# Start of the trunk: squares of the first norm split between ScalarE and VectorE, weight loads and matmul groups reordered, TensorE warm-up added

A Trainium2 kernel in raw Bass, reviewed for correctness before it was run.

## The reference

~~~python
import math
import jax
import jax.numpy as jnp
from jax import lax
import numpy as np
D_MODEL = 1024
BATCH = 1
SEQ = 1024
DEPTH = 2
N_META = 16
HEAD_DIM = 128
HA = 4
HB = 4
DA = HA * HEAD_DIM
DB = HB * HEAD_DIM
CONV_WIDTH = 4
CHUNK = 64
Q_BLOCK = 128
W_IN_COLS = 4 * DA + 2 * HA + 3 * DB
SSM_WIDTH = D_MODEL
GROUP = 16
N_GROUPS = SSM_WIDTH // GROUP
STATE = 64
D_FF = int(math.ceil(8 * D_MODEL / 3 / 256)) * 256
N_EVEN = (DEPTH + 1) // 2
N_ODD = DEPTH // 2
EPS = 1e-6
kernel_name = "hybrid_deltanet_stickbreak_s5_trunk"
def rms_norm(x, w):
    xf = x.astype(jnp.float32)
    y = xf * lax.rsqrt(jnp.mean(xf * xf, axis=-1, keepdims=True) + EPS)
    return (y * w.astype(jnp.float32)).astype(x.dtype)
def gated_rms_norm(o, z, w):
    of = o.astype(jnp.float32)
    y = of * lax.rsqrt(jnp.mean(of * of, axis=-1, keepdims=True) + EPS) * w.astype(jnp.float32)
    return (y * jax.nn.silu(z.astype(jnp.float32))).astype(z.dtype)
def l2_normalize(t):
    return t * lax.rsqrt(jnp.sum(t * t, axis=-1, keepdims=True) + EPS)
def pad_seq(t, front, back):
    return jnp.pad(t, [(0, 0), (front, back)] + [(0, 0)] * (t.ndim - 2))
def causal_depthwise_conv(x, w):
    k_len = w.shape[0]
    return lax.conv_general_dilated(
        x, w[:, None, :], window_strides=(1,), padding=[(k_len - 1, 0)],
        dimension_numbers=("NWC", "WIO", "NWC"), feature_group_count=x.shape[-1])
def gated_delta_rule_chunked(q, k, v, g, beta):
    bsz, seq_len, n_h, dk = q.shape
    dv = v.shape[-1]
    n_chunks = seq_len // CHUNK
    def chunks(t):
        t = t.reshape((bsz, n_chunks, CHUNK, n_h) + t.shape[3:])
        return jnp.moveaxis(jnp.moveaxis(t, 1, 0), 3, 2)
    qc, kc, vc, gc, bc = chunks(q), chunks(k), chunks(v), chunks(g), chunks(beta)
    G = jnp.cumsum(gc, axis=-1)
    incl = jnp.tril(jnp.ones((CHUNK, CHUNK), dtype=bool))
    strict = jnp.tril(jnp.ones((CHUNK, CHUNK), dtype=bool), -1)
    diff = G[..., :, None] - G[..., None, :]
    decay = jnp.where(incl, jnp.exp(jnp.where(incl, diff, 0.0)), 0.0)
    kb = kc * bc[..., None]
    lower = jnp.where(strict, jnp.einsum("nbhid,nbhjd->nbhij", kb, kc) * decay, 0.0)
    eye = jnp.eye(CHUNK, dtype=lower.dtype)
    rhs = jnp.concatenate([vc * bc[..., None], kb * jnp.exp(G)[..., None]], axis=-1)
    sol = lax.linalg.triangular_solve(lower + eye, rhs, left_side=True, lower=True,
                                      unit_diagonal=True)
    u_c, w_c = sol[..., :dv], sol[..., dv:]
    qk = jnp.where(incl, jnp.einsum("nbhid,nbhjd->nbhij", qc, kc) * decay, 0.0)
    q_dec = qc * jnp.exp(G)[..., None]
    k_dec = kc * jnp.exp(G[..., -1:] - G)[..., None]
    g_last = jnp.exp(G[..., -1])
    def step(S, xs):
        qk_n, qd_n, kd_n, u_n, w_n, gl_n = xs
        v_new = u_n - jnp.einsum("bhck,bhkv->bhcv", w_n, S)
        o = jnp.einsum("bhck,bhkv->bhcv", qd_n, S) + jnp.einsum("bhij,bhjv->bhiv", qk_n, v_new)
        S = S * gl_n[..., None, None] + jnp.einsum("bhck,bhcv->bhkv", kd_n, v_new)
        return S, o
    S0 = jnp.zeros((bsz, n_h, dk, dv), dtype=qc.dtype)
    _, o = lax.scan(step, S0, (qk, q_dec, k_dec, u_c, w_c, g_last))
    o = jnp.moveaxis(jnp.moveaxis(o, 2, 3), 0, 1)
    return o.reshape(bsz, seq_len, n_h, dv)
def stick_breaking_attention(q, k, v):
    bsz, seq_len, n_h, dh = q.shape
    n_blocks = -(-seq_len // Q_BLOCK)
    lp = n_blocks * Q_BLOCK
    q, k, v = pad_seq(q, 0, lp - seq_len), pad_seq(k, 0, lp - seq_len), pad_seq(v, 0, lp - seq_len)
    scale = dh ** -0.5
    key_pos = jnp.arange(lp)
    def block(start):
        qb = lax.dynamic_slice_in_dim(q, start, Q_BLOCK, axis=1)
        z = jnp.einsum("bqhd,bkhd->bhqk", qb, k, preferred_element_type=jnp.float32) * scale
        causal = key_pos[None, :] < (start + jnp.arange(Q_BLOCK))[:, None]
        log_1m = jnp.where(causal, jax.nn.log_sigmoid(-z), 0.0)
        csum = jnp.cumsum(log_1m, axis=-1)
        log_w = jax.nn.log_sigmoid(z) + (csum[..., -1:] - csum)
        w = jnp.where(causal, jnp.exp(log_w), 0.0)
        return jnp.einsum("bhqk,bkhd->bqhd", w.astype(v.dtype), v)
    out = lax.map(block, jnp.arange(n_blocks) * Q_BLOCK)
    out = jnp.moveaxis(out, 0, 1).reshape(bsz, lp, n_h, dh)
    return out[:, :seq_len]
def deltanet_stickbreak_mixer(u, w_in, conv_w, a_log, dt_bias, out_norm, w_out):
    bsz, seq_len, _ = u.shape
    proj = u @ w_in
    qkv_a, z_a, b_a, a_a, qkv_b = jnp.split(
        proj, [3 * DA, 4 * DA, 4 * DA + HA, 4 * DA + 2 * HA], axis=-1)
    qkv_a = jax.nn.silu(causal_depthwise_conv(qkv_a, conv_w)).astype(jnp.float32)
    q_a, k_a, v_a = (t.reshape(bsz, seq_len, HA, HEAD_DIM) for t in jnp.split(qkv_a, 3, axis=-1))
    q_a = l2_normalize(q_a) * HEAD_DIM ** -0.5
    k_a = l2_normalize(k_a)
    beta = jax.nn.sigmoid(b_a.astype(jnp.float32))
    g = -jnp.exp(a_log.astype(jnp.float32)) * jax.nn.softplus(
        a_a.astype(jnp.float32) + dt_bias.astype(jnp.float32))
    front = CHUNK - N_META
    back = (-(seq_len + front)) % CHUNK
    o_a = gated_delta_rule_chunked(pad_seq(q_a, front, back), pad_seq(k_a, front, back),
                                   pad_seq(v_a, front, back), pad_seq(g, front, back),
                                   pad_seq(beta, front, back))[:, front:front + seq_len]
    o_a = gated_rms_norm(o_a, z_a.reshape(bsz, seq_len, HA, HEAD_DIM), out_norm)
    q_b, k_b, v_b = (t.reshape(bsz, seq_len, HB, HEAD_DIM) for t in jnp.split(qkv_b, 3, axis=-1))
    o_b = stick_breaking_attention(q_b, k_b, v_b)
    o = jnp.concatenate([o_a.reshape(bsz, seq_len, DA), o_b.reshape(bsz, seq_len, DB)], axis=-1)
    return o @ w_out
def s5_mixer(u, w_in, lam_re, lam_im, log_step, b_re, b_im, c_re, c_im, d_skip, w_glu):
    bsz, seq_len, _ = u.shape
    h = (u @ w_in).astype(jnp.float32)
    hg = h.reshape(bsz, seq_len, N_GROUPS, GROUP)
    lam_re = lam_re.astype(jnp.float32)
    lam_im = lam_im.astype(jnp.float32)
    dt = jnp.exp(log_step.astype(jnp.float32))[:, None]
    mag = jnp.exp(lam_re * dt)
    a_re = mag * jnp.cos(lam_im * dt)
    a_im = mag * jnp.sin(lam_im * dt)
    den = lam_re * lam_re + lam_im * lam_im
    f_re = ((a_re - 1.0) * lam_re + a_im * lam_im) / den
    f_im = (a_im * lam_re - (a_re - 1.0) * lam_im) / den
    b_re = b_re.astype(jnp.float32)
    b_im = b_im.astype(jnp.float32)
    bb_re = f_re[..., None] * b_re - f_im[..., None] * b_im
    bb_im = f_re[..., None] * b_im + f_im[..., None] * b_re
    bu_re = jnp.einsum("gpc,blgc->lbgp", bb_re, hg)
    bu_im = jnp.einsum("gpc,blgc->lbgp", bb_im, hg)
    a_re_l = jnp.broadcast_to(a_re, (seq_len, 1, N_GROUPS, STATE))
    a_im_l = jnp.broadcast_to(a_im, (seq_len, 1, N_GROUPS, STATE))
    def combine(e1, e2):
        ar1, ai1, br1, bi1 = e1
        ar2, ai2, br2, bi2 = e2
        return (ar1 * ar2 - ai1 * ai2, ar1 * ai2 + ai1 * ar2,
                ar2 * br1 - ai2 * bi1 + br2, ar2 * bi1 + ai2 * br1 + bi2)
    _, _, x_re, x_im = lax.associative_scan(combine, (a_re_l, a_im_l, bu_re, bu_im), axis=0)
    y = (jnp.einsum("gcp,lbgp->blgc", c_re.astype(jnp.float32), x_re)
         - jnp.einsum("gcp,lbgp->blgc", c_im.astype(jnp.float32), x_im))
    y = y.reshape(bsz, seq_len, SSM_WIDTH) + d_skip.astype(jnp.float32) * h
    y = jax.nn.gelu(y).astype(u.dtype)
    val, gate = jnp.split(y @ w_glu, 2, axis=-1)
    return val * jax.nn.sigmoid(gate)
def swiglu_ffn(x, w_gate, w_up, w_down):
    return (jax.nn.silu(x @ w_gate) * (x @ w_up)) @ w_down
def setup_inputs(seed: int = 0) -> dict:
    key = jax.random.key(seed)
    ks = jax.random.split(key, 32)
    f32 = jnp.float32
    def nrm(k, shape, scale):
        return jax.random.normal(k, shape, f32) * scale
    def gain(k, shape):
        return 1.0 + 0.02 * jax.random.normal(k, shape, f32)
    dt = jnp.exp(jax.random.uniform(ks[13], (N_EVEN, HA), f32, math.log(1e-3), math.log(1e-1)))
    lam_im0 = jnp.pi * jnp.arange(STATE, dtype=f32)
    return {
        "x": nrm(ks[0], (BATCH, SEQ, D_MODEL), 1.0),
        "meta_tokens": nrm(ks[1], (N_META, D_MODEL), 1.0),
        "norm_mix_pre": gain(ks[2], (DEPTH, D_MODEL)),
        "norm_mix_post": gain(ks[3], (DEPTH, D_MODEL)),
        "norm_ffn_pre": gain(ks[4], (DEPTH, D_MODEL)),
        "norm_ffn_post": gain(ks[5], (DEPTH, D_MODEL)),
        "ffn_w_gate": nrm(ks[6], (DEPTH, D_MODEL, D_FF), D_MODEL ** -0.5),
        "ffn_w_up": nrm(ks[7], (DEPTH, D_MODEL, D_FF), D_MODEL ** -0.5),
        "ffn_w_down": nrm(ks[8], (DEPTH, D_FF, D_MODEL), D_FF ** -0.5),
        "hyb_w_in": nrm(ks[9], (N_EVEN, D_MODEL, W_IN_COLS), D_MODEL ** -0.5),
        "hyb_conv_w": nrm(ks[10], (N_EVEN, CONV_WIDTH, 3 * DA), CONV_WIDTH ** -0.5),
        "dn_a_log": jnp.log(jax.random.uniform(ks[11], (N_EVEN, HA), f32, 1.0, 16.0)),
        "dn_dt_bias": dt + jnp.log(-jnp.expm1(-dt)),
        "dn_out_norm": gain(ks[12], (N_EVEN, HEAD_DIM)),
        "hyb_w_out": nrm(ks[14], (N_EVEN, DA + DB, D_MODEL), (DA + DB) ** -0.5),
        "ssm_w_in": nrm(ks[15], (N_ODD, D_MODEL, SSM_WIDTH), D_MODEL ** -0.5),
        "ssm_lambda_re": -0.5 + 0.01 * jax.random.normal(ks[16], (N_ODD, N_GROUPS, STATE), f32),
        "ssm_lambda_im": lam_im0 + 0.01 * jax.random.normal(ks[17], (N_ODD, N_GROUPS, STATE), f32),
        "ssm_log_step": jax.random.uniform(ks[18], (N_ODD, N_GROUPS), f32, math.log(1e-3), math.log(1e-1)),
        "ssm_b_re": nrm(ks[19], (N_ODD, N_GROUPS, STATE, GROUP), (2 * GROUP) ** -0.5),
        "ssm_b_im": nrm(ks[20], (N_ODD, N_GROUPS, STATE, GROUP), (2 * GROUP) ** -0.5),
        "ssm_c_re": nrm(ks[21], (N_ODD, N_GROUPS, GROUP, STATE), (2 * STATE) ** -0.5),
        "ssm_c_im": nrm(ks[22], (N_ODD, N_GROUPS, GROUP, STATE), (2 * STATE) ** -0.5),
        "ssm_d": nrm(ks[23], (N_ODD, SSM_WIDTH), 1.0),
        "ssm_w_glu": nrm(ks[24], (N_ODD, SSM_WIDTH, 2 * D_MODEL), SSM_WIDTH ** -0.5),
    }
def reference(x, meta_tokens, norm_mix_pre, norm_mix_post, norm_ffn_pre, norm_ffn_post,
              ffn_w_gate, ffn_w_up, ffn_w_down, hyb_w_in, hyb_conv_w, dn_a_log, dn_dt_bias,
              dn_out_norm, hyb_w_out, ssm_w_in, ssm_lambda_re, ssm_lambda_im, ssm_log_step,
              ssm_b_re, ssm_b_im, ssm_c_re, ssm_c_im, ssm_d, ssm_w_glu):
    bsz = x.shape[0]
    meta = jnp.broadcast_to(meta_tokens[None].astype(x.dtype), (bsz, N_META, x.shape[-1]))
    h = jnp.concatenate([meta, x], axis=1)
    for i in range(DEPTH):
        j = i // 2
        hn = rms_norm(h, norm_mix_pre[i])
        if i % 2 == 0:
            m = deltanet_stickbreak_mixer(hn, hyb_w_in[j], hyb_conv_w[j], dn_a_log[j],
                                          dn_dt_bias[j], dn_out_norm[j], hyb_w_out[j])
        else:
            m = s5_mixer(hn, ssm_w_in[j], ssm_lambda_re[j], ssm_lambda_im[j], ssm_log_step[j],
                         ssm_b_re[j], ssm_b_im[j], ssm_c_re[j], ssm_c_im[j], ssm_d[j], ssm_w_glu[j])
        h = h + rms_norm(m.astype(h.dtype), norm_mix_post[i])
        hn = rms_norm(h, norm_ffn_pre[i])
        f = swiglu_ffn(hn, ffn_w_gate[i], ffn_w_up[i], ffn_w_down[i])
        h = h + rms_norm(f, norm_ffn_post[i])
    return h[:, N_META:]
_drawn_inputs = setup_inputs
def setup_inputs(seed=0):
    import zlib
    import numpy as np
    out = dict(_drawn_inputs(seed))
    spreads = {}
    factors = {'norm_mix_post': 2.724,
     'norm_ffn_post': 3.451,
     'dn_out_norm': 5.081,
     'ssm_lambda_re': 200.0,
     'ssm_lambda_im': 30.296,
     'ssm_log_step': 33.28,
     'ssm_b_re': 41.288,
     'ssm_b_im': 41.872,
     'ssm_c_re': 41.576,
     'ssm_c_im': 41.632}
    for name, (base, spread) in spreads.items():
        noise = np.random.default_rng([zlib.crc32(name.encode()), seed]).standard_normal(out[name].shape)
        drawn = base * np.exp(spread * noise) if base else spread * noise
        out[name] = jnp.asarray(drawn.astype(out[name].dtype))
    for name, factor in factors.items():
        out[name] = (out[name] * factor).astype(out[name].dtype)
    return out
~~~

## The kernel before

This version passed the check below.

Parts that the change does not touch are left out, as marked.

~~~python
from contextlib import ExitStack
import numpy as np
import concourse.bass as bass
from concourse import mybir
F32 = mybir.dt.float32
F32R = mybir.dt.float32r
I32 = mybir.dt.int32
ALU = mybir.AluOpType
ACT = mybir.ActivationFunctionType
P = 128
N_META, SEQ, D = 16, 1024, 1024
T = N_META + SEQ
KT = D // P
HEADS = 4
HD = 128
EPS = 1e-6
D_FF = 2816
PAIRS = D_FF // (2 * P)
CUTS = [(0, 352), (352, 344), (696, 344)]
LATE_CUTS = [(N_META, 352 - N_META), (352, 344), (696, 344)]
CW = 352
BLOCKS = (T + P - 1) // P
TAIL = T - (BLOCKS - 1) * P
T_ROWS = BLOCKS * P
FRONT = T_ROWS - T
DQ, DK, DV, DZ, SQ, SK, SV = 0, 4, 8, 12, 16, 20, 24
N_PROJ = 28
FIRST_FILLED = 20
LEVEL_FILL = {(3, 1): 1, (4, 0): 1, (4, 1): 2, (5, 0): 1, (5, 1): 2, (6, 0): 1, (6, 1): 1, (1, 0): 1,
              (1, 1): 2, (2, 0): 1, (2, 1): 2, (3, 0): 1}
FIRST_BLOCK_FILL = {(1, 0): 2, (1, 1): 1, (2, 0): 1, (2, 1): 1, (3, 0): 1, (3, 1): 1}
LAST_LEVEL_FILL = {(4, 1): 2, (5, 0): 1, (5, 1): 2, (6, 0): 1, (6, 1): 2}
G_CH, STATE, CH = 16, 64, 8
N_GROUPS = D // G_CH
S_PAIRS = N_GROUPS // 2
NJ = T // CH
NY = SEQ // CH
FIRST_Y = NJ - NY
QP = 4
GPT = 8
SLOTS = 6
STREAM = [
# ... lines 43 to 52 left out
N_SLABS = sum(n * len(s) for _, n, s in STREAM)
(MIX_PRE, MIX_POST, FFN_PRE, FFN_POST), W_CONV, W_ONORM, A_LOG, DT_BIAS = (
    [0, 16, 32, 48], 64, 112, 113, 114)
N_SMALL = 115
C_ID, C_ONES, C_INCL, C_LEVEL, C_SEL, C_STRICT, C_SHIFT = [P * i for i in (0, 1, 2, 3, 10, 18, 19)]
N_CONST = P * 21
N_CONST_USED = P * 18
LEVELS = 7
HB = P // 2
S_LRE, S_LIM, S_LOG, S_BRE, S_BIM, S_CRE, S_CIM, S_D = 0, 32, 64, 96, 608, 1120, 1632, 2144
N_S5 = S_D + N_GROUPS
S5_EARLY_AT = 11100
TOEPLITZ_LAG = PAIRS - KT
B_BC, B_PHB, B_PHA, B_PR, B_MAG8, B_D = 0, 256, 384, 456, 528, 532
N_TAB = 540
A_WIN, A_PH, A_WOUT = 0, 1024, 2176
A_TOEPLITZ = 3200
N_SET_A, N_SET, N_SET_ALL = 2176, 3200, A_TOEPLITZ + GPT * P
MAG8_AT = 18900
LAGS = 2 * CH - 1
TWO_PI_A = 6.28125
TWO_PI_B = float(np.float32(0.00193500518798828125))
TWO_PI_C = float(2 * np.pi - TWO_PI_A - TWO_PI_B)
GATE_GROUPS = len(CUTS)
GROUPS_BEFORE = {"gates": 0, "in_proj": 3, "w_out_a": 87, "w_out_b": 93, "ssm_in": 111, "glu_a": 135, "glu_b": 147}
# ... lines 78 to 80 left out
V_AT = 4
HEAD_GROUPS = [(i + 4) // 4 for i in range(BLOCKS)]
# ... lines 83 to 87 left out
GATE_DVE = 3
BUILD_MARKS = 25
# ... lines 90 to 126 left out
DN_WORDS = 16 * 512 + 12
# ... lines 128 to 143 left out
LEVELS_OF = [4] + [LEVELS] * (BLOCKS - 1)
# ... lines 145 to 253 left out
def trunk(nc, xT, wstream, small_in, const_in, s5_in, outT):
    with ExitStack() as ctx:
        def sb(name, shape, dt=F32):
            return ctx.enter_context(nc.sbuf_tensor(name, shape, dt))
        def sem(name):
            return ctx.enter_context(nc.semaphore(name))
        resid = [nc.dram_tensor(f"resid{i}", (P, KT, T), F32, kind="Internal").ap() for i in range(3)]
        proj = nc.dram_tensor("proj", (N_PROJ, P, T_ROWS), F32, kind="Internal").ap()
        s5_u = nc.dram_tensor("s5_u", (KT, CH, P, NJ), F32, kind="Internal").ap()
        s5_y = nc.dram_tensor("s5_y", (KT, P, GPT * NY), F32, kind="Internal").ap()
        s5_tab = nc.dram_tensor("s5_tab", (P, KT + 1, N_TAB), F32, kind="Internal").ap()
        s5_set = nc.dram_tensor("s5_set", (KT, P, N_SET_ALL), F32, kind="Internal").ap()
        s5_k = nc.dram_tensor("s5_k", (G_CH, KT, GPT, LAGS * G_CH), F32, kind="Internal").ap()
        x_hi = sb("x_hi", [P, KT, T], F32R)
        x_lo = sb("x_lo", [P, KT, T], F32R)
        with ExitStack() as shared:
            place = lambda name, size: shared.enter_context(nc.sbuf_tensor(name, [P, size], F32))
# ... lines 271 to 283 left out
        AREA = 19264
# ... lines 285 to 294 left out
        psum = ctx.enter_context(nc.psum_tensor("psum", [P, 8, 512], F32))
# ... lines 296 to 309 left out
        up_bank, fill_bank = bank[1], bank[2]
        stage_loaded = [sem(f"stage_loaded{i}") for i in range(2)]
        split_done = sem("split_done")
        high_split = sem("high_split")
        params_loaded = sem("params_loaded")
        zeros_written = sem("zeros_written")
        x_ready = sem("x_ready")
        group_done = sem("group_done")
        group_free = sem("group_free")
        nm_loaded = [sem(f"nm_loaded{i}") for i in range(2)]
        first_loaded = [nm_loaded[0], nm_loaded[1], sem("first_loaded")]
        nm_square = sem("nm_square")
        nm_log = sem("nm_log")
        nm_root = sem("nm_root")
        nm_resid = sem("nm_resid")
        nm_normed = sem("nm_normed")
        nm_high = sem("nm_high")
        nm_sum = sem("nm_sum")
        nm_folded = sem("nm_folded")
        nm_stored = [sem(f"nm_stored{i}") for i in range(2)]
        gate_dve = sem("gate_dve")
        gate_act = sem("gate_act")
        conv_done = sem("conv_done")
        glu_gate = sem("glu_gate")
        glu_mul = sem("glu_mul")
# ... lines 335 to 363 left out
        U_BUFS = len(s5_u_in)
        def u_steps(j):
            tile = dn_result[j // 2][:, j % 2, :] if j < 4 else spare_slots[j % 2][:, 0:T]
            return tile.rearrange("p (s j) -> p s j", s=CH)
        def u_third(j, c):
            a, n = CUTS[c]
            return u_steps(j)[:, :, a // CH:(a + n) // CH].rearrange("p s j -> p j s")
        nv = norm_views(carve, A1)
        norm_sums = bank[7]
        first_h = [nv["h"][0], nv["h"][1], carve(3 * T_ROWS, KT, 344)]
        halves_of = lambda x: [x[:, 4 * i:4 * i + 4] for i in range(2)]
        sq_halves = halves_of(nv["sq"])
        first_sq = [sq_halves, [carve(3 * T_ROWS + KT * 344, 4, 344), carve(A1 + 3 * KT * CW, 4, 344)], sq_halves]
        first_sums = [bank[7], bank[6], bank[7]]
        DOWN_BANKS = 3
        def glu_bank(t, v):
            return bank[6 + v] if t == 2 else bank[2 * (t % 3) + v]
        def sums_of(r, c):
            return first_sums[c] if r == 0 else bank[0] if (r, c) == (4, 2) else norm_sums
        def out_tile(c, place):
            return (place + 4) % 6 if c == 2 else place
        def acc_complete(r, c, half):
            if r == 1:
                return group_free, 6 + GROUPS_BEFORE["w_out_b"] + 6 * (c + 1)
            if r == 3:
                return glu_mul, 3 + 15 + 3 * (c + 1)
            return down_free, DOWN_BANKS + 24 * (PAIRS * r // 2 - 1) + 8 * c + 4 * (half + 1)
        def folded(r):
            return r in (1, 3)
        def fold_event(r, c, m):
# ... lines 394 to 398 left out
        dve_chain_sem = sem("dve_chain")
        def last_reader(name, i, slot):
            if name.startswith("ffn"):
                turn = int(name[3:]) * PAIRS + i
# ... lines 403 to 415 left out
        def _(sp):
# ... lines 417 to 454 left out
                if m + 2 < KT:
                    sp.wait_ge(s5["x"], m + 1)
                    load_phases(m + 2)
                if m:
                    load_y(m - 1)
                if m + 2 < KT:
                    sp.wait_ge(s5["y"], m + 1)
                    load_out_weights(m + 2, s)
                if m and m + 3 < KT:
                    load_u(m + 3)
            sp.dma_start(const[:, 0:2 * P], const_in[:, 0:2 * P]).then_inc(params_loaded, 16)
            sp.dma_start(small[:], small_in).then_inc(params_loaded, 16)
            for c in (1, 2):
                a, n = CUTS[c]
                sp.dma_start(first_h[c][:, :, 0:n], xT[:, :, a:a + n]).then_inc(first_loaded[c], 16)
            for at, end in ((C_INCL, C_LEVEL), (C_SEL, N_CONST_USED)):
                sp.dma_start(const[:, at:end], const_in[:, at:end]).then_inc(zeros_written, 16)
            masks = lambda x: x.rearrange("p (l c) -> p l c", c=P)
            for half, r in enumerate(half_rows):
                cols = slice(HB * half, HB * half + HB)
                at, end = C_LEVEL, C_LEVEL + P * (LEVELS - 1)
                sp.dma_start(masks(const[r, at:end])[:, :, 0:HB], masks(const_in[r, at:end])[:, :, cols]
                             ).then_inc(zeros_written, 16)
                sp.dma_start(const[r, end:end + HB], const_in[r, C_ID:C_ID + P][:, cols]).then_inc(zeros_written, 16)
            def by_channel(name, slab):
                return slab.rearrange("(g c) w -> c g w", g=GPT) if name[0:3] == "glu" else slab
            for name, count, slots in STREAM:
                base = first_slab(name)
                def load(i, name=name, slots=slots, base=base, js=range(SLOTS)):
                    for j, slot in list(enumerate(slots))[js.start:js.stop]:
                        n = base + i * len(slots) + j
                        sp.wait_ge(split_done, n + 1)
                        sp.dma_start(stage[:, slot % 2, :], by_channel(name, wstream[n])
                                     ).then_inc(stage_loaded[slot % 2], 16)
                if name == "ssm_in":
                    load(0)
# ... lines 491 to 500 left out
                    s5_first_loads(1)
                    load_win(2)
                    load_win(3)
                    load_u(2)
                    load_u(3)
                elif name == "glu_a":
                    load(0, js=range(0, 2))
                    for m in range(KT):
                        s5_tile(m)
                        if m in (1, 3):
                            load(0, js=range(2 + m // 2, 3 + m // 2))
                    load_y(KT - 1)
                elif count == 1:
                    load(0)
                elif count == 2:
                    load(0)
                    load(1)
                elif name == "ffn0":
                    with sp.Fori(0, TOEPLITZ_LAG) as i:
                        load(i)
                    sp.wait_ge(zeros_written, 16 * 11)
                    with sp.Fori(TOEPLITZ_LAG, count) as i:
                        load(i)
                        copy_toeplitz(i - TOEPLITZ_LAG)
                else:
# ... lines 526 to 528 left out
        def _(pool):
# ... lines 530 to 532 left out
            def split(name, slots, i, before):
                for j, slot in enumerate(slots):
# ... lines 535 to 537 left out
                    n = first_slab(name) + i * len(slots) + j
                    pool.wait_ge(stage_loaded[h], (use + 1) * 16)
                    if before is not None:
                        pool.wait_ge(*last_reader(before, i - 1, slot))
                    elif slot in last_of:
                        pool.wait_ge(*last_reader(*last_of[slot], slot))
                    if name == "glu_a" and j == 3:
                        pool.wait_ge(s5["x"], KT)
# ... lines 546 to 552 left out
                    else:
                        src, ones_block = per_block(stage[:, h, :]), all_ones
                    pool.tensor_tensor(per_block(w_hi[:, slot, :]), src, ones_block, ALU.mult).then_inc(high_split, 1)
                    pool.wait_ge(high_split, n + 1)
                    pool.tensor_tensor(per_block(w_lo[:, slot, :]), src, per_block(w_hi[:, slot, :]).bitcast(F32),
                                       ALU.subtract).then_inc(split_done, 1)
            all_ones = ones.rearrange("p (a c) -> p a c", a=1).to_broadcast([P, KT, P])
            pool.wait_ge(params_loaded, 32)
# ... lines 561 to 583 left out
        def _(pe):
            mm = pe.matmul
            def gemm(out, slot, k, xk, cut, first, last, hi=x_hi, lo=x_lo):
                a, n = cut
                wk = slice(k * P, k * P + P)
                mm(out[:, 0:n], w_hi[:, slot, wk], hi[:, xk, a:a + n], start=first, stop=False)
                mm(out[:, 0:n], w_hi[:, slot, wk], lo[:, xk, a:a + n], start=False, stop=False)
                return mm(out[:, 0:n], w_lo[:, slot, wk], hi[:, xk, a:a + n], start=False, stop=last)
            def tile_groups(name, i, group0, js=None):
                _, slots = slots_of(name)
                for j, slot in list(enumerate(slots))[js or slice(None)]:
                    pe.wait_ge(split_done, split_value(name, i, j))
                    for c, cut in enumerate(CUTS):
                        g = group0 + (i * len(slots) + j) * len(CUTS) + c
                        pe.wait_ge(group_free, g + 1)
                        for k in range(KT):
                            last = gemm(bank[(j * len(CUTS) + c) % 6], slot, k, k, cut, k == 0, k == KT - 1)
                        last.then_inc(group_done, 1)
            def halved_gemm(out, slot, cut, piece):
                a, n = cut
                for k in range(KT):
# ... lines 605 to 614 left out
                return last
            def first_group(name, b, c):
                pe.wait_ge(split_done, split_value(name, 0, 0))
                halved_gemm(bank[b], slots_of(name)[1][0], CUTS[c], c).then_inc(group_done, 1)
            def cut_groups(name, i, group0, c, places):
                _, slots = slots_of(name)
                for p in places:
                    j = out_tile(c, p)
                    pe.wait_ge(split_done, split_value(name, i, j))
                    pe.wait_ge(group_free, group0 + len(slots) * c + p + 1)
                    for k in range(KT):
                        last = gemm(bank[p], slots[j], k, k, CUTS[c], k == 0, k == KT - 1)
                    last.then_inc(group_done, 1)
            def glu_groups(name, i, item, pair, c, parts=(0, 1)):
                _, slots = slots_of(name)
                for v in parts:
                    pe.wait_ge(split_done, split_value(name, i, 2 * pair + v))
                    if v == 0:
                        pe.wait_ge(glu_mul, item + 1)
                    for k in range(KT):
                        last = gemm(glu_bank(item, v), slots[2 * pair + v], k, k, LATE_CUTS[c], k == 0, k == KT - 1)
                    last.then_inc(group_done, 1)
            def norm_sum(r, c, m):
                n = cuts_of(r)[c][1]
                e = norm_event(r, c, m)
                sums, sq = sums_of(r, c), first_sq[c] if r == 0 else sq_halves
                if r == 0:
                    if c == 2:
                        pe.wait_ge(nm_normed, 2)
                elif r == 4 and c == 2:
                    pe.wait_ge(act_f32, 12 * PAIRS + 1)
                elif r == 4 and c:
                    pe.wait_ge(nm_resid, 2 * (3 * (r - 1) + c))
                elif r and not m:
                    pe.wait_ge(nm_normed, 2 * (3 * r + c))
                elif r:
                    pe.wait_ge(nm_resid, 2 * (3 * (r - 1) + c + 1))
                planes = KT // 2 if folded(r) else KT
                if folded(r):
                    pe.wait_ge(nm_folded, fold_event(r, c, m) + 1)
                for k in range(planes):
                    if k % 4 == 0 and not folded(r):
                        pe.wait_ge(nm_square, 2 * e + k // 4 + 1)
                    last = mm(sums[:, 0:n], ones, sq[k // 4][:, k % 4, 0:n], start=(k == 0), stop=(k == planes - 1))
                last.then_inc(nm_sum, 1)
            zb = s5_build_views(carve, A1)
            def build_turn(m, part):
                if part == 0:
                    pe.wait_ge(s5["m"], m + 1)
                pe.wait_ge(s5["win"], 2 * m + part + 1)
                for q in range(QP):
                    last = pe.transpose(bank[7][:, q * P:q * P + P], zb["m"][part][:, q, :], ident)
                last.then_inc(s5["win_t"], 1)
            def build_k(m):
# ... lines 669 to 674 left out
            def ffn(layer, r):
                name = f"ffn{layer}"
                base = layer * PAIRS
                def hidden(i, c, f, piece=None, between=None):
                    pe.wait_ge(split_done, split_value(name, i, 2 * f + 1))
                    step = (base + i) * 6 + 2 * c + f
                    pe.wait_ge(act_f32, step + 1)
# ... lines 682 to 690 left out
                def down(i, c):
                    pe.wait_ge(act_ready, (base + i) * 6 + 2 * c + 2)
                    for m in range(KT):
                        if m % 4 == 0:
                            pe.wait_ge(split_done, split_value(name, i, 4 + m // 4))
                        pe.wait_ge(down_free, (base + i) * 24 + c * 8 + m + 1)
                        b = bank[4 + (8 * c + m) % DOWN_BANKS]
# ... lines 698 to 736 left out
                hidden(end, 1, 1)
                norm_sum(r + 1, 0, 0)
                hidden(end, 2, 0)
                down(end, 1)
                if r + 1 < 4:
                    norm_sum(r + 1, 0, 1)
                hidden(end, 2, 1)
                norm_sum(r + 1, 1, 0)
                down(end, 2)
                if r + 1 == 4:
                    norm_sum(4, 2, 0)
            pe.wait_ge(params_loaded, 32)
            for c in range(3):
                norm_sum(0, c, 1)
            pe.wait_ge(group_free, 6)
            first_group("gates", 3, 0)
            first_group("gates", 4, 1)
            first_group("in_proj", 0, 0)
            first_group("in_proj", 1, 1)
            first_group("gates", 5, 2)
            first_group("in_proj", 2, 2)
            tile_groups("in_proj", 0, GATE_GROUPS, slice(1, 4))
            with pe.Fori(1, FIRST_FILLED // 4) as i:
                tile_groups("in_proj", i, GATE_GROUPS)
            rows = carve(0, T_ROWS)
            pe.wait_ge(gate_dve, GATE_DVE)
            for n in range(BLOCKS):
                last = pe.transpose(bank[6 + n // 8][:, n % 8 * 64:n % 8 * 64 + 64], rows[0:64, n * P:n * P + P],
                                    ident[0:64, 0:64])
            last.then_inc(cols_done, 1)
            def in_proj_steps(first, count):
                for at in range(first, first + count):
                    group, k = divmod(at, KT)
# ... lines 770 to 772 left out
                    if k == 0:
                        if c == 0:
                            pe.wait_ge(split_done, split_value("in_proj", i, j))
                        pe.wait_ge(group_free, g + 1 if tile == 0 else 6 + g)
                    out = bank[c] if tile == 0 else fill_bank
                    last = gemm(out, j, k, k, CUTS[c], k == 0, k == KT - 1)
                    if k == KT - 1:
                        last.then_inc(group_done, 1)
            in_proj_steps(0, 3 * KT)
            v = dn_views(carve)
# ... lines 783 to 788 left out
            def dn_sum_k(n):
                pe.wait_ge(dn["squares"], 2 * n + 1)
                if n:
                    pe.wait_ge(dn["rq"], n)
                mm(b_x, ones, v["rk"], start=True, stop=True).then_inc(dn["sums"], 1)
            def dn_sum_q(n):
                pe.wait_ge(dn["squares"], 2 * n + 2)
                pe.wait_ge(dn["kd"], n + 1)
                mm(b_x, ones, v["rq"], start=True, stop=True).then_inc(dn["sums"], 1)
            def dn_bcast_g(n):
                if n:
                    pe.wait_ge(dn["qk"], n)
                heads(lambda h, hs: mm(b_y[:, hs], const[0:64, C_SEL + h * P:C_SEL + h * P + P], rows[0:64, n * P:n * P + P],
                                       start=True, stop=True)).then_inc(dn["bcast_g"], 1)
            def dn_bcast_b(n):
                if n:
                    pe.wait_ge(dn["vt"], n)
                heads(lambda h, hs: mm(b_z[:, hs], const[0:64, C_SEL + (4 + h) * P:C_SEL + (5 + h) * P],
                                       rows[0:64, n * P:n * P + P], start=True, stop=True)).then_inc(dn["bcast_b"], 1)
            def dn_kk(n):
                w = v[n % 2]
# ... lines 810 to 812 left out
            def dn_k_turn(n):
                w = v[n % 2]
                pe.wait_ge(dn["kq"], n + 1)
                heads(lambda h, hs: pe.transpose(b_z[:, hs], w["k"][:, hs], ident)).then_inc(dn["k_t"], 1)
            def dn_v_turn(n):
                w = v[n % 2]
                pe.wait_ge(dn["kds"], n + 1)
                heads(lambda h, hs: pe.transpose(b_z[:, hs], w["v"][:, hs], ident)).then_inc(dn["v_t"], 1)
            def dn_qk(n):
                w = v[n % 2]
# ... lines 823 to 883 left out
            def dn_vn(n):
                w = v[n % 2]
                pe.wait_ge(dn["rhs"], n + 1)
                pe.wait_ge(dn["u_new"], n + 1)
                heads(lambda h, hs: mm(b_s1[:, hs], w["u"][:, hs], w["vt"][:, hs], start=True, stop=True)).then_inc(dn["vn"], 1)
            def dn_o(n, part):
                w = v[n % 2]
# ... lines 891 to 905 left out
            def dn_o_turn(n):
                pe.wait_ge(dn["o_norm"], n + 1)
                heads(lambda h, hs: pe.transpose(b_s0[:, hs], v[n % 2]["vt"][:, hs], ident)).then_inc(dn["o_t"], 1)
            def dn_level(n, lev, between_products=(), behind=()):
                dn_level_p(n, lev)
# ... lines 911 to 917 left out
            filled = [3 * KT]
            def fill(count):
                in_proj_steps(filled[0], count)
                filled[0] += count
# ... lines 922 to 1027 left out
            def ssm_piece(i, c, tiles=range(4)):
                for j in tiles:
                    pe.wait_ge(split_done, split_value("ssm_in", i, j))
                    g = GROUPS_BEFORE["ssm_in"] + 12 * i + 4 * c + j
                    pe.wait_ge(group_free, g + 1)
                    if (i, j) == (0, 0):
                        halved_gemm(bank[4 * c % 6], 0, CUTS[c], 6 + c).then_inc(group_done, 1)
                        continue
                    for k in range(KT):
                        last = gemm(bank[(4 * c + j) % 6], j, k, k, CUTS[c], k == 0, k == KT - 1)
                    last.then_inc(group_done, 1)
            def ssm_late(hs):
                for h in hs:
                    j, c = divmod(h, 3)
                    if c == 0:
                        pe.wait_ge(split_done, split_value("ssm_in", 1, j))
                    if h > 1:
                        pe.wait_ge(group_free, 6 + GROUPS_BEFORE["ssm_in"] + 12 + h - 1)
                    for k in range(KT):
                        last = gemm(bank[6 + h % 2], j, k, k, CUTS[c], k == 0, k == KT - 1)
                    last.then_inc(group_done, 1)
            ssm_piece(0, 0, (0, 1))
            norm_sum(2, 1, 1)
# ... lines 1051 to 1088 left out
            def glu_steps(items, ks):
                for t in items:
                    for v in range(2):
                        j = 2 * (t // 3) + v
                        if ks.start == 0:
                            pe.wait_ge(split_done, split_value("glu_a", 0, j))
                        for k in ks:
                            pe.wait_ge(s5["lo"], k + 1)
                            last = gemm(glu_bank(t, v), slots_of("glu_a")[1][j], k, k, LATE_CUTS[t % 3], k == 0, k == KT - 1)
                        if ks.stop == KT:
                            last.then_inc(group_done, 1)
            ssm_late((0,))
            pe.wait_ge(group_free, 6 + GROUPS_BEFORE["ssm_in"] + 12)
# ... lines 1102 to 1147 left out
        def _(act):
            A = nc.scalar.activation
# ... lines 1150 to 1159 left out
                elif c == 2:
                    act.wait_ge(x_ready, 2 * (3 * r + 1))
                elif r > 0:
                    act.wait_ge(x_ready, 2 * (3 * (r - 1) + (3 if c == 0 else 2)))
                act.dma_start(nv["h"][c % 2][:, :, 0:n], stream_in[r][:, :, a:a + n]).then_inc(nm_loaded[c % 2], 16)
            def norm_square(r, c, m):
                a, n = cuts_of(r)[c]
                e = norm_event(r, c, m)
                sq = first_sq[c] if r == 0 else sq_halves
                if r == 0:
                    act.wait_ge(first_loaded[c], 16)
                x = first_h[c][:, :, 0:n] if r == 0 else nv["h"][c % 2][:, :, 0:n] if m else acc[:, :, a:a + n]
                if r == 0 and c == 2:
                    act.wait_ge(nm_sum, 1)
                elif r:
                    act.wait_ge(nm_sum, e)
                for half in range(2):
                    ks = slice(4 * half, 4 * half + 4)
                    if r and not m:
                        act.wait_ge(*acc_complete(r, c, half))
                    elif r:
                        act.wait_ge(nm_resid, 2 * (3 * (r - 1) + c) + half + 1)
                    A(sq[half][:, :, 0:n], x[:, ks], ACT.Square).then_inc(nm_square, 1)
            def norm_root(r, c, m):
                n = cuts_of(r)[c][1]
                e = norm_event(r, c, m)
                rs = sums_of(r, c)[:, 0:n]
                nc.scalar.preload_act_table_set("natural_log_exp_and_others")
                act.wait_ge(nm_sum, e + 1)
                A(rs, rs, ACT.Ln, scale=1.0 / D, bias=eps_col).then_inc(nm_log, 1)
                act.wait_ge(nm_log, e + 1)
                A(rs, rs, ACT.Exp, scale=-0.5).then_inc(nm_root, 1)
            def norm_store(r, c):
# ... lines 1193 to 1195 left out
                for ks in parts:
                    act.wait_ge(nm_resid, 2 * (3 * (r - 1) + c) + ks.stop // 4)
                    act.dma_start(stream_out[r][:, ks, o:o + n], nv["h"][c % 2][:, ks, 0:n]
                                  ).then_inc(nm_stored[c % 2], 16)
            def norm_high(r, c):
                a, n = cuts_of(r)[c]
                h = first_h[c] if r == 0 else nv["h"][c % 2]
                for half in range(2):
                    ks = slice(4 * half, 4 * half + 4)
                    act.wait_ge(nm_normed, 2 * (3 * r + c) + half + 1)
                    A(x_hi[:, ks, a:a + n], h[:, ks, 0:n], ACT.Copy).then_inc(nm_high, 1)
            norm_load(0, 0)
            act.wait_ge(eps_ready, 3)
            for _i in range(6):
                act.sem_inc(group_free, 1)
            for i in range(2):
                act.sem_inc(proj_stored[i], 16)
            for i in range(4):
                act.sem_inc(u_stored[i], 16)
            norm_square(0, 0, 1)
            norm_square(0, 1, 1)
            norm_root(0, 0, 1)
            norm_square(0, 2, 1)
            norm_root(0, 1, 1)
            norm_high(0, 0)
            norm_high(0, 1)
            norm_root(0, 2, 1)
            norm_high(0, 2)
            early = s5_tables(carve, S5_EARLY_AT)
            act.wait_ge(x_ready, 6)
            act.dma_start(early["par"], s5_in).then_inc(s5["params"], 16)
            rows = carve(0, T_ROWS)
            ga, gb = carve(T_ROWS, T_ROWS), carve(2 * T_ROWS, T_ROWS)
            nc.scalar.preload_act_table_set("natural_log_exp_and_others")
            act.wait_ge(nm_normed, 6)
            ch(A(gate_col[0:4, :], small[0:4, A_LOG:A_LOG + 1], ACT.Exp))
            act.wait_ge(gate_dve, 1)
            for c, (a, n) in enumerate(CUTS):
                act.wait_ge(group_done, (1, 2, 5)[c])
                at = FRONT + a
                A(rows[32:36, at:at + n], bank[3 + c][32:36, 0:n], ACT.Exp, scale=-1.0)
                A(ga[0:4, at:at + n], bank[3 + c][0:4, 0:n], ACT.Identity, bias=small[0:4, DT_BIAS:DT_BIAS + 1]
                  ).then_inc(group_free, 1)
            cb, ct, po = conv_views(carve)
            def proj_store(u, s):
                act.dma_start(proj[u][:, FRONT:T_ROWS], po[s % 2]).then_inc(proj_stored[s % 2], 16)
            def conv_tiles(i):
                for s in range(4):
                    u = 4 * i + s
                    par = s % 2
                    act.wait_ge(conv_done, u + 1)
                    for c, (a, n) in enumerate(CUTS):
                        act.wait_ge(group_done, GATE_GROUPS + 3 * u + c + 1)
                        A(cb[par][:, 3 + a:3 + a + n], bank[(3 * s + c) % 6][:, 0:n], ACT.Copy).then_inc(group_free, 1)
                    act.wait_ge(conv_done, u + 3)
# ... lines 1251 to 1254 left out
            def plain_tiles(tiles, func, scale=1.0):
                for u in tiles:
# ... lines 1257 to 1259 left out
                    for c, (a, n) in enumerate(CUTS):
                        act.wait_ge(group_done, GATE_GROUPS + 3 * u + c + 1)
                        last = A(po[par][:, a:a + n], bank[(3 * s + c) % 6][:, 0:n], func, scale=scale)
                        last.then_inc(group_free, 1)
# ... lines 1264 to 1343 left out
            def filled_evac(group):
# ... lines 1345 to 1348 left out
                if c == 0 and tile > 1:
                    act.wait_ge(proj_stored[u % 2], 16 * (1 + u // 2))
                act.wait_ge(group_done, g + 1)
                A(filled_out[u % 2][:, a:a + n], (bank[c] if tile == 0 else fill_bank)[:, 0:n], ACT.Copy
                  ).then_inc(group_free, 1)
                if c == len(CUTS) - 1:
                    act.wait_ge(group_free, 6 + g + 1)
                    act.dma_start(proj[u][:, FRONT:T_ROWS], filled_out[u % 2]).then_inc(proj_stored[u % 2], 16)
            def filled_evac_at(n, lev):
                if n and lev in (1, 4):
# ... lines 1359 to 1414 left out
            def dn_high(half):
                A(x_hi[:, 2 * half:2 * half + 2, :], dn_result[half], ACT.Copy).then_inc(dn["o_hi"], 1)
            dn_square_k(0)
            dn_square_q(0)
# ... lines 1419 to 1682 left out
            def ssm_evac(i, c, js):
                a, n = CUTS[c]
                for j in js:
                    g = GROUPS_BEFORE["ssm_in"] + 4 * c + j
                    act.wait_ge(group_done, g + 1)
                    A(u_third(j, c), bank[(4 * c + j) % 6][:, 0:n].rearrange("p (j s) -> p j s", s=CH),
                      ACT.Copy).then_inc(group_free, 1)
# ... lines 1690 to 1692 left out
            def ssm_late_evac(hs):
                for h in hs:
# ... lines 1695 to 1697 left out
                    if c == 0 and j > 1:
                        act.wait_ge(u_moved[j % 2], 16)
                    act.wait_ge(group_done, g + 1)
                    A(u_third(4 + j, c), bank[6 + h % 2][:, 0:n].rearrange("p (j s) -> p j s", s=CH),
                      ACT.Copy).then_inc(group_free, 1)
# ... lines 1703 to 1780 left out
            def glu_sigmoid(items):
                for t in items:
                    n = LATE_CUTS[t % 3 if t < 15 else (t - 15) // 3][1]
                    act.wait_ge(group_done, GROUPS_BEFORE["glu_a"] + 2 * t + 2)
                    act.wait_ge(glu_mul, t + 2)
                    A(gate[t % 2][:, 0:n], glu_bank(t, 1)[:, 0:n], ACT.Sigmoid).then_inc(glu_gate, 1)
# ... lines 1787 to 1811 left out
        def _(dve):
            V = nc.vector
# ... lines 1814 to 1838 left out
            def square_fold(r, c, m):
                n = cuts_of(r)[c][1]
                dve.wait_ge(nm_square, 2 * norm_event(r, c, m) + 2)
                low, high = (x[:, :, 0:n] for x in sq_halves)
                V.tensor_tensor(low, low, high, add).then_inc(nm_folded, 1)
            def norm_pre(r, c):
                n = cuts_of(r)[c][1]
                h, rr = first_h[c] if r == 0 else nv["h"][c % 2], norm_scale(r, c, 1)
                if r > 0:
                    dve.wait_ge(nm_stored[c % 2], 16 * (r if c == 1 else 2 * (r - 1) + c // 2 + 1))
                for k in range(KT):
# ... lines 1850 to 1852 left out
                    if k % 4 == 3:
                        last.then_inc(nm_normed, 1)
            def norm_low(r, c, halves=(0, 1)):
                a, n = cuts_of(r)[c]
                h = first_h[c] if r == 0 else nv["h"][c % 2]
# ... lines 1858 to 1862 left out
            V.memset(sb_eps[:, 0:1], EPS).then_inc(eps_ready, 1)
            V.memset(sb_eps[:, 1:2], EPS * HD).then_inc(eps_ready, 1)
            V.memset(carve(18300, FRONT), 0.0).then_inc(eps_ready, 1)
            for s_, k_ in ((act_f32, 2), (down_free, DOWN_BANKS), (conv_done, 2), (glu_mul, 3), (proj_out, 2)):
                for _i in range(k_):
                    dve.sem_inc(s_, 1)
            rows = carve(0, T_ROWS)
            ga, gb, keep = carve(T_ROWS, T_ROWS), carve(2 * T_ROWS, T_ROWS), carve(3 * T_ROWS, T_ROWS)
            ch(V.memset(rows, 0.0))
            ch(V.memset(ga, 0.0))
            ch.sync()
            V.memset(gb, 0.0).then_inc(gate_dve, 1)
            dve.wait_ge(params_loaded, 32)
            norm_pre(0, 0)
            norm_pre(0, 1)
            norm_low(0, 0)
            norm_low(0, 1)
            norm_pre(0, 2)
            norm_low(0, 2)
            cb, ct, po = conv_views(carve)
            dve.wait_ge(x_ready, 6)
            ch(V.memset(keep, 1.0))
            ch.sync()
            ch(V.memset(keep.rearrange("p (b t) -> p b t", t=P)[:, :, 0:1], 0.0))
            for i in range(2):
                ch(V.memset(cb[i][:, 0:3], 0.0))
            ch.sync()
            with dve.Fori(0, 3) as i:
                ch.enter(i, 0, 12)
                for s in range(4):
                    u, par = 4 * i + s, s % 2
# ... lines 1894 to 2445 left out
            LOWS_BEHIND = {5: (0, 1), 6: (2, 3), 7: (4, 5, 6, 7)}
# ... lines 2447 to 2476 left out
def kernel(**inputs):
# ... lines 2478 to 2539 left out
    aps = [nc.dram_tensor(k, a.shape, F32, kind="ExternalInput").ap() for k, a in arrays.items()]
    out = nc.dram_tensor("outT", (P, KT, SEQ), F32, kind="ExternalOutput").ap()
# ... lines 2542 to 2546 left out
~~~

## The change

The change shortens the path from the first load to the first projection. VectorE squares the second and third column cuts of the input while ScalarE squares only the first. The sync queue brings the two weight slabs needed first ahead of the last third of x. TensorE runs 16 dummy matmuls to warm up and starts the gate and in_proj groups of cut 0 before the norm sum of cut 2. Counts on `nm_square` are topped up so that every later norm keeps its event number.

~~~diff
--- before.py
+++ after.py
@@ -318,8 +318,9 @@
         group_free = sem("group_free")
         nm_loaded = [sem(f"nm_loaded{i}") for i in range(2)]
         first_loaded = [nm_loaded[0], nm_loaded[1], sem("first_loaded")]
         nm_square = sem("nm_square")
+        first_square = sem("first_square")
         nm_log = sem("nm_log")
         nm_root = sem("nm_root")
         nm_resid = sem("nm_resid")
         nm_normed = sem("nm_normed")
@@ -372,9 +373,11 @@
         norm_sums = bank[7]
         first_h = [nv["h"][0], nv["h"][1], carve(3 * T_ROWS, KT, 344)]
         halves_of = lambda x: [x[:, 4 * i:4 * i + 4] for i in range(2)]
         sq_halves = halves_of(nv["sq"])
-        first_sq = [sq_halves, [carve(3 * T_ROWS + KT * 344, 4, 344), carve(A1 + 3 * KT * CW, 4, 344)], sq_halves]
+        first_sq = [sq_halves, [carve(3 * T_ROWS + KT * 344, 4, 344), carve(A1 + 3 * KT * CW, 4, 344)],
+                    [dn_result[i].rearrange("p h t -> p (h t)")[:, 0:4 * 344].rearrange("p (k t) -> p k t", k=4)
+                     for i in range(2)]]
         first_sums = [bank[7], bank[6], bank[7]]
         DOWN_BANKS = 3
         def glu_bank(t, v):
             return bank[6 + v] if t == 2 else bank[2 * (t % 3) + v]
@@ -463,11 +466,16 @@
                 if m and m + 3 < KT:
                     load_u(m + 3)
             sp.dma_start(const[:, 0:2 * P], const_in[:, 0:2 * P]).then_inc(params_loaded, 16)
             sp.dma_start(small[:], small_in).then_inc(params_loaded, 16)
-            for c in (1, 2):
+            def load_first_x(c):
                 a, n = CUTS[c]
                 sp.dma_start(first_h[c][:, :, 0:n], xT[:, :, a:a + n]).then_inc(first_loaded[c], 16)
+            load_first_x(1)
+            for n, slot in ((0, 5), (1, 0)):
+                sp.wait_ge(split_done, n + 1)
+                sp.dma_start(stage[:, slot % 2, :], wstream[n]).then_inc(stage_loaded[slot % 2], 16)
+            load_first_x(2)
             for at, end in ((C_INCL, C_LEVEL), (C_SEL, N_CONST_USED)):
                 sp.dma_start(const[:, at:end], const_in[:, at:end]).then_inc(zeros_written, 16)
             masks = lambda x: x.rearrange("p (l c) -> p l c", c=P)
             for half, r in enumerate(half_rows):
@@ -509,8 +517,14 @@
                         s5_tile(m)
                         if m in (1, 3):
                             load(0, js=range(2 + m // 2, 3 + m // 2))
                     load_y(KT - 1)
+                elif name == "gates":
+                    pass
+                elif name == "in_proj":
+                    load(0, js=range(1, 4))
+                    with sp.Fori(1, count) as i:
+                        load(i)
                 elif count == 1:
                     load(0)
                 elif count == 2:
                     load(0)
@@ -640,8 +654,10 @@
                 sums, sq = sums_of(r, c), first_sq[c] if r == 0 else sq_halves
                 if r == 0:
                     if c == 2:
                         pe.wait_ge(nm_normed, 2)
+                    if c:
+                        pe.wait_ge(first_square, 2 * c)
                 elif r == 4 and c == 2:
                     pe.wait_ge(act_f32, 12 * PAIRS + 1)
                 elif r == 4 and c:
                     pe.wait_ge(nm_resid, 2 * (3 * (r - 1) + c))
@@ -652,9 +668,9 @@
                 planes = KT // 2 if folded(r) else KT
                 if folded(r):
                     pe.wait_ge(nm_folded, fold_event(r, c, m) + 1)
                 for k in range(planes):
-                    if k % 4 == 0 and not folded(r):
+                    if k % 4 == 0 and not folded(r) and (r or c == 0):
                         pe.wait_ge(nm_square, 2 * e + k // 4 + 1)
                     last = mm(sums[:, 0:n], ones, sq[k // 4][:, k % 4, 0:n], start=(k == 0), stop=(k == planes - 1))
                 last.then_inc(nm_sum, 1)
             zb = s5_build_views(carve, A1)
@@ -745,14 +761,17 @@
                 down(end, 2)
                 if r + 1 == 4:
                     norm_sum(4, 2, 0)
             pe.wait_ge(params_loaded, 32)
-            for c in range(3):
-                norm_sum(0, c, 1)
+            for _i in range(16):
+                mm(bank[5][:, 0:P], ones, ident, start=True, stop=True)
+            norm_sum(0, 0, 1)
+            norm_sum(0, 1, 1)
             pe.wait_ge(group_free, 6)
             first_group("gates", 3, 0)
+            first_group("in_proj", 0, 0)
+            norm_sum(0, 2, 1)
             first_group("gates", 4, 1)
-            first_group("in_proj", 0, 0)
             first_group("in_proj", 1, 1)
             first_group("gates", 5, 2)
             first_group("in_proj", 2, 2)
             tile_groups("in_proj", 0, GATE_GROUPS, slice(1, 4))
@@ -1168,11 +1187,9 @@
                 sq = first_sq[c] if r == 0 else sq_halves
                 if r == 0:
                     act.wait_ge(first_loaded[c], 16)
                 x = first_h[c][:, :, 0:n] if r == 0 else nv["h"][c % 2][:, :, 0:n] if m else acc[:, :, a:a + n]
-                if r == 0 and c == 2:
-                    act.wait_ge(nm_sum, 1)
-                elif r:
+                if r:
                     act.wait_ge(nm_sum, e)
                 for half in range(2):
                     ks = slice(4 * half, 4 * half + 4)
                     if r and not m:
@@ -1212,16 +1229,13 @@
                 act.sem_inc(proj_stored[i], 16)
             for i in range(4):
                 act.sem_inc(u_stored[i], 16)
             norm_square(0, 0, 1)
-            norm_square(0, 1, 1)
-            norm_root(0, 0, 1)
-            norm_square(0, 2, 1)
-            norm_root(0, 1, 1)
-            norm_high(0, 0)
-            norm_high(0, 1)
-            norm_root(0, 2, 1)
-            norm_high(0, 2)
+            for _i in range(4):
+                act.sem_inc(nm_square, 1)
+            for c in range(3):
+                norm_root(0, c, 1)
+                norm_high(0, c)
             early = s5_tables(carve, S5_EARLY_AT)
             act.wait_ge(x_ready, 6)
             act.dma_start(early["par"], s5_in).then_inc(s5["params"], 16)
             rows = carve(0, T_ROWS)
@@ -1230,9 +1244,9 @@
             act.wait_ge(nm_normed, 6)
             ch(A(gate_col[0:4, :], small[0:4, A_LOG:A_LOG + 1], ACT.Exp))
             act.wait_ge(gate_dve, 1)
             for c, (a, n) in enumerate(CUTS):
-                act.wait_ge(group_done, (1, 2, 5)[c])
+                act.wait_ge(group_done, (1, 3, 5)[c])
                 at = FRONT + a
                 A(rows[32:36, at:at + n], bank[3 + c][32:36, 0:n], ACT.Exp, scale=-1.0)
                 A(ga[0:4, at:at + n], bank[3 + c][0:4, 0:n], ACT.Identity, bias=small[0:4, DT_BIAS:DT_BIAS + 1]
                   ).then_inc(group_free, 1)
@@ -1871,15 +1885,18 @@
             ch(V.memset(rows, 0.0))
             ch(V.memset(ga, 0.0))
             ch.sync()
             V.memset(gb, 0.0).then_inc(gate_dve, 1)
+            for c in (1, 2):
+                dve.wait_ge(first_loaded[c], 16)
+                n = CUTS[c][1]
+                for half in range(2):
+                    x = first_h[c][:, 4 * half:4 * half + 4, 0:n]
+                    V.tensor_tensor(first_sq[c][half][:, :, 0:n], x, x, mul).then_inc(first_square, 1)
             dve.wait_ge(params_loaded, 32)
-            norm_pre(0, 0)
-            norm_pre(0, 1)
-            norm_low(0, 0)
-            norm_low(0, 1)
-            norm_pre(0, 2)
-            norm_low(0, 2)
+            for c in range(3):
+                norm_pre(0, c)
+                norm_low(0, c)
             cb, ct, po = conv_views(carve)
             dve.wait_ge(x_ready, 6)
             ch(V.memset(keep, 1.0))
             ch.sync()
~~~

## The check

The check is the build for the chip, then a run in the instruction-level simulator with its race detector on. The run must end, and the outputs must be finite and agree with the reference within bounds. The ways it can end:

A. it passes
B. a data race: two accesses to the same memory (SBUF, PSUM or DRAM) that nothing orders, a PSUM bank conflict among them
C. a semaphore race: a wait that different increments can meet, or an increment or clear that is not ordered with a wait and can change what the wait sees
D. deadlock or hang: instructions wait on each other for ever, whether the build finds the cycle, the simulator stops, or the run times out
E. NaN or inf turns up in an output or on the way
F. wrong values: finite, but they differ from the reference by more than the check allows
G. a read of memory that was never written or still holds another tile's data, or an access out of bounds
H. the build refuses the kernel: no space, an operand or instruction that the hardware rules do not allow, or a check of the builder such as low-precision accumulation
I. the chip stops the program with an error

## The review, before the run

**`nm_square` (least trusted).** Before the change, all six increments of round 0 came from ScalarE activations, in order. Now `norm_square(0, 0, 1)` issues two Squares with `.then_inc(nm_square, 1)`. Directly behind them stands `for _i in range(4): act.sem_inc(nm_square, 1)`, with no wait between.

The total is still 2 + 4 = 6, so later waits such as `2 * e + k // 4 + 1` and the one in `square_fold` keep their values. The order is the problem.

The increment of a Square fires when it completes. `sem_inc` is a semaphore operation of the sequencer. The Trainium skill (PSUM — Partial Sum Buffer) says that the sequencer waits only for earlier engine instructions to be dispatched, so such an increment does not signal their completion.

In `norm_sum(0, 0, 1)` TensorE waits for `nm_square` >= 1 before planes 0–3 and >= 2 before planes 4–7. Each Square covers 4 × 352 = 1408 elements, over a microsecond on ScalarE. The four bare increments can take the count to 4 while both Squares are in flight. Either wait can then be met by a Square or by a `sem_inc`. In the second case TensorE reads `sq_halves` before it is written.

The kernel shows elsewhere that ScalarE program order is not enough. `filled_evac` waits on its own `group_free` before its `dma_start`, and `norm_root` waits on `nm_log` between Ln and Exp. Most of the other visible `sem_inc` calls seed a semaphore before that engine's own increments of it. An `act.wait_ge(nm_square, 2)` before the loop is missing.

**`first_square`.** VectorE is the only producer: 2 increments for cut 1, then 2 for cut 2. TensorE waits for `2 * c` = 2 and 4. Safe.

**`first_h` overwritten by `norm_pre`.** For cuts 1 and 2, `norm_pre` comes after the chain `first_square`, `nm_sum`, `nm_root`, so the squares have read their input. Safe.

**Square buffers.** Both halves are [P, 4, 344] and n is 344. `dn_result[i]` holds 2 × 1040 = 2080 words and 1376 are used. Its placement is not shown. If it shared bytes with cut 1's squares or the gate slot, that would be a race.

**`nm_loaded[1]`.** VectorE now waits for it in place of ScalarE. Later reloads stay ordered through `x_ready`. Safe.

**Bank 7.** `norm_sum(0, 2, 1)` still waits for `nm_normed` >= 2, after VectorE has read the cut 0 scale. **Bank 5.** The warm-up writes it and the next writer is also TensorE, with `start=True`. `ones` and `ident` are covered by `params_loaded` >= 32. Safe.

**Group counts.** The order is gates 0, in_proj 0, gates 1, in_proj 1, gates 2, in_proj 2, so the gates finish at 1, 3 and 5, as the new tuple says. In_proj tile 0 is read at 4, 5 and 6, when its groups finished at 2, 4 and 6. `group_free` becomes 7, 8 and 9 for tile 1, as before.

**Weight stream.** Slabs 0 and 1 are issued by hand with the same `split_done` waits and `slot % 2` parity. `gates` then does nothing, and `in_proj` loads j = 1..3 followed by trips from 1. No slab is doubled or skipped if the hidden slots are 5 and 0.

**Deadlock.** `norm_sum(0, 2, 1)` stands behind two cut 0 groups. These need `x_ready` from `norm_low(0, 0)`, which needs `norm_high(0, 0)`. ScalarE issues that before `norm_root(0, 2, 1)`. VectorE waits for the third x load, which follows only the two slab loads. No cycle.

**Numerics.** x·x in fp32 replaces the Square activation. Safe.

A 0.29, B 0.09, C 0.52, D 0.03, E 0.02, F 0.01, G 0.02, H 0.02, I 0.00

Forecast: C

## The result

The version failed with a semaphore race.

~~~text
SemaphoreRace: PE (I-1235) waits for semaphore $112 nm_square >= 1, which can be met by Activation (I-12120) (incremented it to 1) and also by Activation (I-12122) (incremented it to 3), Activation (I-12123) (incremented it to 4), Activation (I-12124) (incremented it to 5), Activation (I-12125) (incremented it to 6): on hardware the wait may pass after either.
~~~

## The repair

A later version passed the same check. Against the failing version:

~~~diff
--- before.py
+++ after.py
@@ -1224,23 +1224,23 @@
             norm_load(0, 0)
             act.wait_ge(eps_ready, 3)
             for _i in range(6):
                 act.sem_inc(group_free, 1)
             for i in range(2):
                 act.sem_inc(proj_stored[i], 16)
             for i in range(4):
                 act.sem_inc(u_stored[i], 16)
             norm_square(0, 0, 1)
-            for _i in range(4):
-                act.sem_inc(nm_square, 1)
             for c in range(3):
                 norm_root(0, c, 1)
                 norm_high(0, c)
+            for _i in range(4):
+                act.sem_inc(nm_square, 1)
             early = s5_tables(carve, S5_EARLY_AT)
             act.wait_ge(x_ready, 6)
             act.dma_start(early["par"], s5_in).then_inc(s5["params"], 16)
             rows = carve(0, T_ROWS)
             ga, gb = carve(T_ROWS, T_ROWS), carve(2 * T_ROWS, T_ROWS)
             nc.scalar.preload_act_table_set("natural_log_exp_and_others")
             act.wait_ge(nm_normed, 6)
             ch(A(gate_col[0:4, :], small[0:4, A_LOG:A_LOG + 1], ACT.Exp))
             act.wait_ge(gate_dve, 1)
~~~

## Which parts matter

Each of these was run through the same check:

- only the part of the repair at lines 1233 to 1234 (from `for _i in range(4):`) of the failing version: deadlocked ("DeadlockException: Deadlock detected! / simulate(): machine quiescent with 32 timeline(s) still parked — deadlock: /   core 0 I-13426: parked on SemWait { wait: SyncWait { sync_type: semaphore, id: 119, ant_name: Some("nm_sum"), wait_mode: sem_ge_imm, wait_value: Some(4), wait_reg: None }, receive_overhead_ns: 8 }")
- only the part of the repair at lines 1238 to 1238 (from `early = s5_tables(carve, S5_EARLY_AT)`) of the failing version: failed with a semaphore race, as before

## Why

**Before.** Round 0 of the norm made six ScalarE Squares, each ending in `.then_inc(nm_square, 1)`. All six increments of `nm_square` came from activations of one engine.

**The fault.** The change leaves only `norm_square(0, 0, 1)`, which issues two Squares. Directly behind it stands
`for _i in range(4):`
`act.sem_inc(nm_square, 1)`
with no wait in between. The total is still 2 + 4 = 6, so later event numbers fit. The kind of increment is different. A Square increments when it completes; a bare `sem_inc` does not wait for the Squares in front of it to finish.

**The arithmetic.** On TensorE, `norm_sum(0, 0, 1)` waits `pe.wait_ge(nm_square, 2 * e + k // 4 + 1)`, which is >= 1 and then >= 2 for event 0. In the simulated run I-12120 brought the count to 1 and I-12122 to I-12125 brought it to 3, 4, 5 and 6. The printed code fits this: two Squares and then four `sem_inc`, six consecutive numbers, with the unlisted I-12121 as the second Square. That mapping is inferred from the count. Nothing orders the four bare increments behind the first Square's completion, or behind TensorE's wait. The wait for >= 1 may therefore pass on a Square or on a `sem_inc`, and that is what the tool reports.

**The repair.** It moves the same four increments behind the loop over `norm_root(0, c, 1)` and `norm_high(0, c)`. `norm_root` holds ScalarE at `act.wait_ge(nm_sum, e + 1)`. The first increment of `nm_sum` comes from the last matmul of `norm_sum(0, 0, 1)`, behind both `nm_square` waits on TensorE. When ScalarE reaches the moved loop, both waits have been met, and only by the Squares. Cuts 1 and 2 of round 0 do not wait on `nm_square`, because of `(r or c == 0)`, so the late top-up starves nobody in that round.

This is a cure. The order of signal and data is restored, and the total remains 6.

**The parts.** Both halves of the move are needed.

- Deleting the early increments alone removed the race but deadlocked with a wait for `nm_sum` >= 4. Round 0 makes three increments of `nm_sum`, so the fourth belongs to the first norm sum of round 1, which is folded. In code order on TensorE, `pe.wait_ge(nm_folded, fold_event(r, c, m) + 1)` comes before that sum's matmuls. On VectorE, `square_fold` waits for `nm_square` >= 2 * 3 + 2 = 8 before it increments `nm_folded`. Without the top-up only 2 + 2 = 4 increments exist by then. The fold never runs, the sum is never made, and the waiter for `nm_sum` >= 4 stays parked. This chain is read from the code, taking the events to be numbered in order.
- Adding the late increments alone keeps the early ones, and it failed with the race as before.

**Not settled.** The deadlock message does not name the parked engine. No output of the failing version is shown. An `act.wait_ge(nm_square, 2)` before the early loop should also order the increments; not run.

## On a chip

Yes, harm is possible: the four increments could let TensorE read `sq_halves` while the Squares are still in flight, giving a wrong mean square for cut 0. This rests on the Trainium skill (PSUM — Partial Sum Buffer), which says that semaphore operations run on the sequencer and that it waits only for earlier engine instructions to be dispatched, not completed. No run on a chip is shown.

## The review in hindsight

The review named the cause and chose the right letter. The deciding step was to keep the count apart from the order: "The total is still 2 + 4 = 6" and then "The order is the problem." It compared the source of each increment, an activation that signals on completion against a bare `sem_inc`, and set both against TensorE's waits for >= 1 and >= 2. It predicted that "Either wait can then be met by a Square or by a `sem_inc`", which is the tool's message for the first of the two.

Its proposed wait, `act.wait_ge(nm_square, 2)`, differs from the repair, which moves the loop behind waits that already existed. The proposal was not run. No real flaw shows in the steps that led to the forecast.

## What to carry to other kernels

When work moves to another engine and bare semaphore increments make up the count, check when they can fire as well as their sum. A bare increment behind an engine instruction is not a completion signal, so check that a wait or an explicit drain orders it behind the completions which the lower-valued waits on that semaphore are meant to see. Do not simply drop the top-up either: here, removing it without putting it back starved a later round and deadlocked.
